# A change to a kernel

A Trainium2 kernel in raw Bass. Each change is traced through the code before it is run; then its result is given, and at the end why.

## The inputs

From the reference program:

~~~python
D_MODEL = 1024
BATCH = 1
SEQ = 256
DEPTH = 2
HEAD_DIM = 64
N_HEADS_TOTAL = D_MODEL // HEAD_DIM
N_HEADS_A = N_HEADS_TOTAL // 4
N_HEADS_B = N_HEADS_TOTAL // 4
N_HEADS_C = N_HEADS_TOTAL // 2
N_KV_C = N_HEADS_C // 4
N_IDX_HEADS = 4
IDX_DIM = HEAD_DIM
TOPK_MAX = 256
WINDOW = 128
BLOCK = 128
ROPE_THETA = 10000.0
NORM_EPS = 1e-6
MIX_WIDTH = N_HEADS_TOTAL * HEAD_DIM
D_FF = -(-8 * D_MODEL // (3 * 256)) * 256
_COLS = (N_HEADS_A * HEAD_DIM, HEAD_DIM, HEAD_DIM,
         N_IDX_HEADS * IDX_DIM, IDX_DIM, N_IDX_HEADS,
         N_HEADS_B * HEAD_DIM, N_HEADS_B * HEAD_DIM, N_HEADS_B * HEAD_DIM,
         N_HEADS_C * HEAD_DIM, N_KV_C * HEAD_DIM, N_KV_C * HEAD_DIM)
IN_COLS = sum(_COLS)
CTX_LEN = 256
GRID_W = 64
EPS = 1e-6
A_HEADS = 4
A_QK = 128
A_V = 256
A_WIDTH = A_HEADS * A_V
A_CHUNK = 64
F_BIAS_LO = 3.0
F_BIAS_HI = 6.0
B_HEADS = 8
B_QK = 64
B_V = 128
B_WIDTH = B_HEADS * B_V
B_QBLOCK = 128
ROPE_AXIS_DIM = B_QK // 2
C_GROUPS = 4
N_BRANCH = 3
def setup_inputs(seed=0):
    out = dict(first_inputs(seed))
    for name, value in second_inputs(seed + 1).items():
        if name != "x":
            out[name + "_2"] = value
    return out
def setup_inputs(seed=0):
    import zlib
    import numpy as np
    out = dict(_drawn_inputs(seed))
    spreads = {}
    factors = {'ln1': 3.11,
     'ln2': 6.24,
     'qn_a': 8.0,
     'kn_a': 8.0,
     'qn_c': 8.0,
     'kn_c': 8.0,
     'sinks': 8.0,
     'g_out': 5.735,
     'norm_w_2': 8.0,
     'b_ada_2': 3.649,
     'a_norm_w_2': 8.0,
     'q_norm_w_2': 8.0,
     'k_norm_w_2': 8.0,
     'lambda_q1_2': 8.0,
     'lambda_k1_2': 8.0,
     'lambda_q2_2': 6.339,
     'lambda_k2_2': 8.0,
     'subln_w_2': 8.0}
    for name, (base, spread) in spreads.items():
        noise = np.random.default_rng([zlib.crc32(name.encode()), seed]).standard_normal(out[name].shape)
        drawn = base * np.exp(spread * noise) if base else spread * noise
        out[name] = jnp.asarray(drawn.astype(out[name].dtype))
    for name, factor in factors.items():
        out[name] = (out[name] * factor).astype(out[name].dtype)
    return out
~~~

## The kernel

This version passes the check below. Parts that the changes do not touch are left out, as marked.

~~~python
import numpy as np
import concourse.bass as bass
from concourse import mybir
from contextlib import ExitStack
P = 128
T = 256
D = 1024
KC = D // P
DEPTH = 2
D_FF = 2816
FC = D_FF // P
BEGUN = 1
BIG = 1.0e30
GONE = -3.0e38
TOPK = T // 4
PLACE = (0, 2, 1, 3)
EPS = 1e-6
UNIT = KC * P
V_UNITS, QK_UNITS, WO_UNITS, FF_UNITS, DOWN_UNITS = 4, 16, KC, 2 * FC, 3 * KC
FIRST_UNITS = V_UNITS + QK_UNITS + WO_UNITS + FF_UNITS + DOWN_UNITS
SECOND = [("ag", 2), ("aqk", 8), ("av", 8), ("az", 8), ("ao", 8), ("amerge", 16),
          ("bq", 8), ("bk", 8), ("bv", 8), ("bz", 8), ("cu", 8), ("bmerge", 16),
          ("cz", 8), ("cmerge", 16), ("out", 8)]
SECOND_UNITS = sum(n for _, n in SECOND)
MOD1, MOD2 = 48, 24
STRIP = P // 4
GROUP = 4 * 4 * P
LAYER_GROUPS = MOD1 * P // GROUP
FIRST_GROUPS = DEPTH * LAYER_GROUPS
GROUPS = FIRST_GROUPS + DEPTH * MOD2 * P // GROUP
STEPS = GROUPS * KC
LEAD = KC
BESIDE = LAYER_GROUPS
LAYER_STEPS = (2 + BESIDE) * KC, 3 * KC
BESIDE_HALVES = 2 * BESIDE * KC
BESIDE_FIRST = 2 * (LEAD + 2 * KC)
IN_UNITS = V_UNITS + QK_UNITS
VALUES, QUERY_C, QUERY_A = 4, 10, 14
KEYS = (3, 2)
SWAPPED = (8, 9)
GAIN_OF = {2: 8, 3: 7, **{QUERY_C + i: 3 for i in range(4)}, QUERY_A: 0, QUERY_A + 1: 0}
ROPES = ((0, 2), (2, 1), (3, 2), (6, 2), (8, 2), (10, 2))
TURNS = len(ROPES)
KEY_ROPES = {2: 1}
INDEX_KEYS = (2, 5)
HEADS = {"c0": (6, (3, 4), 1, 4, 0), "c1": (8, (4, 3), 2, 6, 64), "a": (10, (5, 2), 0, 0, 128),
         "b": (12, 14, 3, 2, 256)}
SCORED = [(g, n) for g in ("b", "c0", "c1", "a") for n in range(2)]
SOFT = SCORED[2:]
TILES = [("c0", 0), ("b", 0), ("c0", 1), ("b", 1), ("c1", 0), ("c1", 1), ("a", 0), ("a", 1)]
PARITY = {"c0": 0, "b": 1, "c1": 0, "a": 1}
QK_STEPS, TURN_STEPS = 8, 8
# ... lines 53 to 60 stand in the diff
def _places(sizes):
    at, out = 0, {}
    for name, n in sizes:
        out[name] = at
        at += n
    return out, at
CONST, COMMON_W = _places([("ident", P), ("ones", P), ("heads", P)])
FIRST_CONST, FIRST_W = _places([("rot", P), ("cos", T), ("sin", T), ("causal", 2 * T), ("strict", 2 * T),
                                ("band", 2 * T)])
SECOND_CONST, SECOND_W = _places([("axrot", P), ("axcos", T), ("axsin", T), ("lower", P), ("upper", P),
                                  ("dft", 6 * P)])
CONST.update({k: COMMON_W + v for k, v in [*FIRST_CONST.items(), *SECOND_CONST.items()]})
CONST_W = COMMON_W + max(FIRST_W, SECOND_W)
PAR1, PAR1_W = _places([("ln1", KC), ("ln2", KC), ("bmod", MOD1), ("gain", 9), ("gout", KC),
                        ("sinks", 8)])
PAR2, PAR2_W = _places([("norm", KC), ("bada", MOD2), ("bif", 1), ("anorm", KC), ("qn", 1),
                        ("kn", 1), ("subln", 1)])
def constants():
    f = np.float32
    first, second = np.zeros((P, COMMON_W + FIRST_W), f), np.zeros((P, COMMON_W + SECOND_W), f)
    r = np.arange(P)
    def put(name, a):
        c = second if name in SECOND_CONST else first
        c[:a.shape[0], CONST[name]:CONST[name] + a.shape[1]] = a
    put("ident", np.eye(P, dtype=f))
    put("ones", np.ones((P, P), f))
    put("heads", (r[:, None] // 64 == r[None, :] // 64).astype(f))
    def rotation(half):
        m = np.zeros((P, P), f)
        for o in range(P):
            if o % (2 * half) < half:
                m[o + half, o] = -1.0
            else:
                m[o - half, o] = 1.0
        return m
    put("rot", rotation(32))
    put("axrot", rotation(16))
    inv = (1.0 / (f(10000.0) ** (np.arange(0, 64, 2, dtype=f) / f(64)))).astype(f)
    ang = inv[r % 32][:, None] * np.arange(T, dtype=f)[None, :]
    put("cos", np.cos(ang))
    put("sin", np.sin(ang))
    inv = (f(10000.0) ** (-np.arange(0, 32, 2, dtype=f) / f(32))).astype(f)
    t = np.arange(T)
    pos = np.where((r % 64 < 32)[:, None], (t // 64)[None, :], (t % 64)[None, :]).astype(f)
    ang = inv[r % 16][:, None] * pos
    put("axcos", np.cos(ang))
    put("axsin", np.sin(ang))
    q = (np.arange(2)[None, :, None] * P + r[:, None, None])
    s = np.arange(T)[None, None, :]
    put("causal", np.where(s <= q, 0, -BIG).astype(f).reshape(P, 2 * T))
    put("strict", np.where(s < q, 0, -BIG).astype(f).reshape(P, 2 * T))
    put("band", np.where((s <= q) & (q - s < 128), 0, -BIG).astype(f).reshape(P, 2 * T))
    put("lower", np.where(r[:, None] <= r[None, :], 0, -BIG).astype(f))
    put("upper", np.where(r[:, None] >= r[None, :], 0, -BIG).astype(f))
    angle = lambda freq: 2 * np.pi * ((r[:, None] * freq[None, :]) % T) / T
    even, odd = np.arange(P, 0, -2), np.arange(P - 1, 0, -2)
    rows, more = angle(even), angle(odd)
    zero = np.ones((P, 1))
    tables = [np.cos(rows), zero, np.sin(rows[:, 1:]), np.cos(more), np.sin(more)]
    for o in range(2):
        cols = angle(2 * r + o)
        tables += [np.cos(cols), np.sin(cols)]
    put("dft", (np.concatenate(tables, 1) / 16).astype(f))
    return first, second[:, COMMON_W:]
def build(nc, stream, mods, consts, consts2, par1, par2, lam, ccols, xT, ctxT, outT):
    f32, f32r, bf16 = mybir.dt.float32, mybir.dt.float32r, mybir.dt.bfloat16
    ALU, ACT, AX = mybir.AluOpType, mybir.ActivationFunctionType, mybir.AxisListType
    PER = FIRST_UNITS
    ctx = ExitStack()
    def sb(name, shape, dt=f32):
        return ctx.enter_context(nc.sbuf_tensor(name, shape, dt))
    def sem(name):
        return ctx.enter_context(nc.semaphore(name))
    C = sb("C", [P, CONST_W])
    XX = sb("XX", [P, KC, 2 * T])
    with nc.sbuf_tensor("ARF", [P, 16416], f32) as ARF:
        pass
    AR = sb("AR", [P, 16416], f32r)
    WH = sb("WH", [P, 4, KC, P], f32r)
    WL = sb("WL", [P, 4, KC, P], f32r)
    RAW = sb("RAW", [P, 4, KC // 2, P])
    P1 = sb("P1", [P, DEPTH, PAR1_W])
    P2 = sb("P2", [P, DEPTH, PAR2_W])
    CC = sb("CC", [P, 3, KC])
    CA = sb("CA", [P, 3, KC])
    CT = sb("CT", [P, 2, 3, KC])
    M1 = sb("M1", [P, DEPTH, MOD1])
    A1 = sb("A1", [P, DEPTH, 2, KC])
    M2 = sb("M2", [P, DEPTH, MOD2, 2])
    A2 = sb("A2", [P, DEPTH, KC, 2])
    COL = sb("COL", [P, 64])
    EPSC = sb("EPSC", [P, 2])
    UC = sb("UC", [P, 8, 4])
    LM = sb("LM", [P, 2 * DEPTH + 2 * DEPTH])
    LR = sb("LR", [P, 2, DEPTH])
    BC = sb("BC", [P, 2, 8])
    QN = sb("QN", [P, 3, 64])
    QV2 = M1[:, :, :].rearrange("p a b -> p (a b)")[:, 0:64]
    OC = P1[:, :, :].rearrange("p a b -> p (a b)")[:, 0:16 * KC].rearrange("p (i a b) -> p i a b", i=4, a=KC)
    with nc.sbuf_tensor("WORK", [P, 22528], f32) as WORK:
        pass
    WR = sb("WR", [P, 22528], f32r)
    def const(name, n=P):
        return C[:, CONST[name]:CONST[name] + n]
    ident, ones, heads = const("ident"), const("ones"), const("heads")
    X = XX[:, :, T:2 * T]
    H1 = AR[:, 0:2 * KC * T].rearrange("p (s k t) -> p s k t", s=2, k=KC)
    HID = AR[:, 2 * KC * T:2 * KC * T + 2 * FC * T].rearrange("p (s k t) -> p s k t", s=2, k=FC)
    OS = AR[:, 2 * KC * T:4 * KC * T].rearrange("p (s k t) -> p s k t", s=2, k=KC)
    def work(at, *shape, of=WORK):
        n = int(np.prod(shape))
        v = of[:, at:at + n]
        names = "abcd"[:len(shape)]
        if len(shape) > 1:
            v = v.rearrange(f"p ({' '.join(names)}) -> p {' '.join(names)}",
                            **{names[i]: shape[i] for i in range(len(shape))})
        return v
    F = work(0, QK_UNITS, T)
    V = work(4096, 2, 512)
    OT = work(5120, 2, 16, 64)
    VK, YK = work(5120, 3, T), work(5888, 3, T)
    SM = work(7168, 2, 4, T)
    PR = work(9216, 2, 4, T)
    SQK, SQQ = work(9216, 3, T), work(9984, 6, T)
    PT = work(11264, 2, 3, 4, P)
    RO, SN = work(11520, 2, 2, T), work(12544, 2, 2, T)
    WK = work(14336, 2, T)
    SQO = [work(at, T) for at in (14848, 14848 + T, 0, T)]
    PRX = [XX[:, 4 * n:4 * n + 4, 0:T] for n in range(2)]
# ... lines 190 to 196 stand in the diff
    MT = work(20992, 16, STRIP)
    CW = work(21504, KC, STRIP)
    RS = work(20480, 2, T)
    SQ = work(7168, KC, T)
    NX = work(9216, KC, T)
    STK = work(15360, 4, T)
    OSUM, OMS, OV, OY = (work(20480 + 32 * i, 2, 16) for i in range(4))
    BAND, IDB, SELB = (work(at, n).bitcast(bf16) for at, n in ((21760, T), (22016, STRIP * 2), (22080, T)))
    BAND, SELB = (x.rearrange("p (n t) -> p n t", n=2) for x in (BAND, SELB))
    QRS, QV = work(22336, 2, 3, 4), work(22360, 2, 3, 4)
    TOP = work(22384, 2, 8)
    H2 = AR[:, 0:8192].rearrange("p (s k t) -> p s k t", s=2, k=KC)
    Y2 = AR[:, 8192:16384].rearrange("p (s k t) -> p s k t", s=2, k=KC)
    YB = work(0, KC, 2 * T)
    KB = work(4096, KC, 2 * T)
    V2 = work(8192, 4, D)
    ACC = work(12288, KC, 2 * T)
    SQ2 = work(12288, KC, 2 * T)
    GT = work(12288, 2 * T)
    GI, GF, CF = work(12800, 2, 2 * T), work(13824, 2, 2 * T), work(14848, 2, 2 * T)
    QKH, QKL = (work(4096 * i, KC, 2 * T, of=WR) for i in range(2))
    VH = AR[:, 8192:8192 + 16 * (T + 2)].rearrange("p (b h c) -> p b h c", b=4, h=4)
    VL = AR[:, 12320:16416].rearrange("p (b h c) -> p b h c", b=4, h=4)
    HT = work(0, 4, 4, 2 * P)
    EBF, EBL = (work(8192, 2, 10, P, of=x) for x in (WORK, WR))
    CM, TG = work(8192, 2, 2 * T), work(10752, 2, 2 * T)
    G = work(12288, KC, 2 * T)
    CMX = work(16384, 2, 2 * T, of=WR)
    NMS, NMD = (work(17408 + 1024 * i, 2, 2 * T) for i in range(2))
    EBH = work(19456, 2, 10, P, of=WR)
    WASTE = work(10752, 4, 2 * P)
    EC, DEN = work(22272, 8, 4), work(22304, 4)
    MSQ, RSQ, VSQ = (work(22308 + 16 * i, 4, 4) for i in range(3))
    PICK = work(22402, 4, of=WR)
    NX2, RS2 = work(16384, KC, 2 * T), work(20480, 2, 2 * T)
    SG, SZ = work(20480, 2, 2 * T), work(21504, 2, 2 * T)
    SQB, RB = work(16384, 2, 2 * T), work(17408, 2, 2 * T)
    TC, TS = work(18432, 2, T), work(18944, 2, T)
    PB, WT = work(19456, 2, 2, 2 * T), work(21504, 2, 4, P)
    YS = work(21504, 2, 2 * T)
    FOLD, SINES = work(17408, 4, T), work(18432, 4, 2, P)
    VP = work(19456, 2, 2 * T)
    SZ2 = work(12288, KC, 2 * T, of=ARF)
    SQH = work(16384, 2, 2 * T)
    LAM, LT = work(11264, DEPTH, 4, 64), work(11776, 2, DEPTH, 64)
    PS = ctx.enter_context(nc.psum_tensor("PS", [P, 8, 512], f32))
    consts_in, consts2_in = sem("consts_in"), sem("consts2_in")
    c_in, common_in, x_in, later_in = sem("c_in"), sem("common_in"), sem("x_in"), sem("later_in")
    raw_full = [sem(f"raw_full{i}") for i in range(4)]
    hi_done = sem("hi_done")
    lo_done = [sem("lo_done_dve"), sem("lo_done_pool")]
    unit_done = sem("unit_done")
    bank_read = [sem(f"bank_read{i}") for i in range(4)]
    mod_full = [sem(f"mod_full{i}") for i in range(4)]
    raw_far = [sem(f"lead_full_then_raw_far{h}") for h in range(4)]
    lead_full = raw_far + [sem(f"lead_full{h}") for h in range(8, 2 * LEAD)]
    mod_used, group_read, mods_ready = (sem(n) for n in ("mod_used", "group_read", "mods_ready"))
    dve_chain, act_chain = sem("dve_chain"), sem("act_chain")
    cexp, cact = sem("cexp"), sem("cact")
    sq_done, sum_done, rstd_done = sem("sq_done"), sem("sum_done"), sem("rstd_done")
    sq_added, ctx_sq, ctx_added = sem("sq_added"), sem("ctx_sq"), sem("ctx_added")
    nx_done, nhi_done, norm_done = sem("nx_done"), sem("nhi_done"), sem("norm_done")
    ms_done, mr_done, rx_done, k_normed = sem("ms_done"), sem("mr_done"), sem("rx_done"), sem("k_normed")
    stats_done, qs_read, qs_done, band_done, sel_done = (
        sem(n) for n in ("stats_done", "qs_read", "qs_done", "band_done", "sel_done"))
    index_done, index_read, stick_read = sem("index_done"), sem("index_read"), sem("stick_read")
    sticks, c_spread = sem("sticks"), sem("c_spread")
    mod_read = sem("mod_read")
    rot_done, cosd, rot_read = sem("rot_done"), sem("cosd"), sem("rot_read")
    rope_done = sem("rope_done")
    scores, masked, exped = sem("scores"), sem("masked"), sem("exped")
    turned, pt_ready, pv_done, o_read = sem("turned"), sem("pt_ready"), sem("pv_done"), sem("o_read")
    o_summed = sem("o_summed")
    bl, bq = sem("bl"), sem("bq")
    osum, ors, o_scaled, o_turned, ohi, olo = (sem(n) for n in ("osum", "ors", "o_scaled", "o_turned", "ohi", "olo"))
    ffsig, ffhi, ff_done = sem("ffsig"), sem("ffhi"), sem("ff_done")
    out_done = sem("out_done")
    lam_r, lam_e, swapped = sem("lam_r"), sem("lam_e"), sem("swapped")
    gprep, gdve, gexp, gturn, uc_done = (sem(n) for n in ("gprep", "gdve", "gexp", "gturn", "uc_done"))
    st_done, nm_full, nms = (sem(n) for n in ("st_done", "nm_full", "nms"))
    qk_hi, v_hi, cm_hi, cm_done = (sem(n) for n in ("qk_hi", "v_hi", "cm_hi", "cm_done"))
    ehi, elo, heads_sq, heads_rs, heads_normed, heads_turned = (
        sem(n) for n in ("ehi", "elo", "heads_sq", "heads_rs", "heads_normed", "heads_turned"))
    nmd, decayed, weighted, num_done, post_done = (sem(n) for n in ("nmd", "decayed", "weighted", "num_done", "post_done"))
    q2_read, q2_root, swap_read, prx = (sem(n) for n in ("q2_read", "q2_root", "swap_read", "prx"))
    sq2, sum2, var2, root2, on2, ot2 = (sem(n) for n in ("sq2", "sum2", "var2", "root2", "on2", "ot2"))
    o_sig = sem("o_sig")
    sig_done, gated, yhi, y_done = (sem(n) for n in ("sig_done", "gated", "yhi", "y_done"))
    c_copied, acc_done, ahi, a_done = (sem(n) for n in ("c_copied", "acc_done", "ahi", "a_done"))
    pms, prs, pscaled, prot, pcos, psin, p_done = (
        sem(n) for n in ("pms", "prs", "pscaled", "prot", "pcos", "psin", "p_done"))
    s2, mx2, ex2, w2, t2, wt2, pv2, ob2 = (sem(n) for n in ("s2", "mx2", "ex2", "w2", "t2", "wt2", "pv2", "ob2"))
    f1, f1_read, f2, f2_read, f_copied = (sem(n) for n in ("f1", "f1_read", "f2", "f2_read", "f_copied"))
    block = ctx.enter_context(nc.Block())
    total = DEPTH * PER + DEPTH * SECOND_UNITS
    class Chain:
        def __init__(self, eng, s):
            self.eng, self.s, self.n = eng, s, 0
        def __call__(self, ins):
            ins.then_inc(self.s, 1)
            self.n += 1
        def wait(self):
            self.eng.wait_ge(self.s, self.n)
    def earlier(u):
        layer = (FIRST_UNITS - DOWN_UNITS + KC) // 4
        done = min(u // FIRST_UNITS, DEPTH)
        return done * layer + (u - done * FIRST_UNITS) // 4
    def evicted(eng, u):
        eng.wait_ge(bank_read[u % 4], earlier(u) + 1)
    INDEX = PS[:, 5:7, :].rearrange("p a (b t) -> p (a b) t", b=2)
    def banks(n):
        return PS[:, 2 * n:2 * n + 2, :].rearrange("p a (b t) -> p (a b) t", b=2)
    def exchange(u):
        return u < DEPTH * PER and u % PER in SWAPPED
    def prepared(n):
        return n - sum(1 for l in range(DEPTH) for x in SWAPPED if l * PER + x < n)
# ... lines 313 to 319 stand in the diff
        skipped = (u - prepared(u)) // 2
        if not widened(u):
            return u // 2 + 1 - skipped - (WIDE_TURNS if u >= WIDE_END else 0)
        turn = (u - WIDE_FROM) // 4 + 1
        return 1 + turn if u % 4 >= 2 else WIDE_FROM // 2 - skipped + turn
    def raw_wait(eng, u, half, units_on=0):
        eng.wait_ge(raw_signal(u, half), 16 * raw_uses(u) + (4 if widened(u) else 8) * units_on)
    def order(group):
        return group if group < LAYER_GROUPS else group - BESIDE
    def by_head(x):
        return x.rearrange("p (a b) -> p b a", a=2)
    def looped(eng, base, count, step, body):
        with eng.Fori(0, count // step) as i:
            for j in range(step):
                body(i, j)
    def stages(l):
        at, out = DEPTH * FIRST_UNITS + l * SECOND_UNITS, {}
        for name, n in SECOND:
            out[name] = at
            at += n
        return out
    def cover(d, c, l):
        low = 2 * l
        if d == 0:
            return [(max(c, low), 4)]
        found = {0: [(0, 1), (2, 4)], 1: [(0, 4)], 2: [(2, 3)], 3: [(2, 4)]}[c]
        return [(max(a, low), b) for a, b in found if b > low]
    def beyond(d, c, l):
        out = []
        for a, b in cover(d, c, l):
            if a <= c < b:
                out += [(a, c), (c + 1, b)]
            else:
                out.append((a, b))
        return [(a, b) for a, b in out if a < b]
    def tiles(l):
        return [(h, n) for h in range(8) for n in range(2 * l, 4)]
    def tile_base(l):
        return 32 * l
    def parts(l):
        return range(l, 2)
    def block_pairs(l):
        return range(2 * l, 4, 2)
    def pair_bank(e, a, l):
        return 0 if e == 7 and a == 2 and l == 0 else 4
    def pairs_past(e, a, l):
        return 16 * l + (2 - l) * e + (a // 2 - l)
    def per_head(l):
        return 4 - 2 * l
    def unit_cuts(l):
        return [(0, KC)] if l else [(0, 3), (3, 6), (6, KC)]
    def pieces(f, l):
        parts, last = unit_cuts(l), 8 * per_head(l) - 1
        if f < 0:
            return [(0, p) for p in range(len(parts))]
        begun = {1 + (x - 1) * last // 7: x for x in range(1, 8)}
        return [(begun[f - p], p) for p in range(len(parts)) if f - p in begun]
    def ended(f, l):
        return [x for x, p in pieces(f, l) if p == len(unit_cuts(l)) - 1]
    def ended_since(f, steps, l):
        return ended(f - steps, l) if f >= steps else []
    def fourier_items(l):
        return [(p, y) for p in parts(l) for y in range(4)], 8 * l, 8 + 16 * l
    def summed(i, l):
        h, r = divmod(i - 3, per_head(l))
        return [h - 1] if r == 0 and h >= 1 else []
    def turned_to(h):
        return (4, 6, 7, 5)[h % 4]
    def cells(d, l):
        return {x: n for n, x in enumerate((c, a) for c in range(4) for y, z in cover(d, c, l) for a in range(y, z))}
    def score_at(c, a, l):
        if l:
            return c * 2 * P + (a - 2) * P
        return c * 4 * P + a * P if c < 2 else (c + 2) * 2 * P + (a - 2) * P
    def score_runs(d, l):
        runs = []
        for (c, a), n in cells(d, l).items():
            at = score_at(c, a, l)
            if runs and runs[-1][1] + runs[-1][2] * P == at:
                runs[-1][2] += 1
# ... lines 400 to 403 left out
    def second_pe(pe, feature_unit, token_pair, units_begun):
        def layer(l):
# ... lines 406 to 460 left out
            def numerator(e, first):
# ... lines 462 to 466 left out
                elif past:
                    pe.wait_ge(post_done, past)
                for a in range(first, first + 2):
                    bank = pair_bank(e, first, l) + a - first
                    from_ = [c for c in range(4) if (c, a) in at]
                    for i, c in enumerate(from_):
                        begin, end = i == 0, i == len(from_) - 1
# ... lines 474 to 476 left out
                        last = pe.matmul(PS[:, bank, 0:T + 2], low, VH[:, c, h, :], start=False, stop=end)
# ... lines 478 to 603 left out
            def piece(x, begin, end):
# ... lines 605 to 611 left out
                for k in range(begin, end):
# ... lines 613 to 615 left out
                if end == KC:
# ... lines 617 to 677 left out
    def second_pool(pool, lows, first):
# ... lines 679 to 688 left out
        for l in range(DEPTH):
            st = stages(l)
            lows(first, st["bq"] + 4)
            for x in range(8):
                lows(st["bq"] + x + 4, st["bq"] + x + 5)
                cosine(l, x)
            for x in range(8):
                lows(st["bk"] + x + 4, st["bk"] + x + 5)
# ... lines 697 to 701 left out
        lows(first, total)
    def second_act(act, done, next_high, high_half, exponentials, sigmoids, gate_functions, inverse_root, chain, root, squared):
        def layer(l):
# ... lines 705 to 707 left out
            root(RS2[:, 1, :], PS[:, 6, :], 1.0 / D, rstd_done)
# ... lines 709 to 733 left out
            def halves(b):
                def body(j):
# ... lines 736 to 739 left out
                    elif j % 2:
# ... lines 741 to 1004 left out
    def second_dve(dve, done, next_low, refine, chain, refined, squares_added):
        def layer(l):
# ... lines 1007 to 1009 left out
            refined(RS2[:, 1, :], RS2[:, 0, :], PS[:, 6, :], 1.0 / D)
# ... lines 1011 to 1178 left out
            def lows(name, count=8):
                b = st[name]
                looped(dve, b, count, 4, lambda i, j: next_low(b, i, j))
# ... lines 1182 to 1365 left out
            for i, (p, y) in enumerate(items):
                dve.wait_ge(f_copied, copied + len(items) + i + 1)
                bank = PS[:, 4 + i % 4, :].rearrange("p (o t) -> p o t", o=2)
                rows = YB[:, 2 * y:2 * y + 2, p * T:(p + 1) * T]
                cosines, sines = (x.rearrange("p o (a b) -> p o a b", a=2)
                                  for x in (bank[:, :, 0:P], SINES[:, i % 4, :, :]))
                after = rows[:, :, P:T].rearrange("p o (b a) -> p o a b", a=2)
                until = rows[:, :, 1:P + 1][:, :, ::-1].rearrange("p o (b a) -> p o a b", a=2)
                chain(dve.tensor_tensor(after, cosines, sines, ALU.add))
                dve.tensor_copy(rows[:, :, 0:1], bank[:, :, P:P + 1])
                chain.wait()
                dve.tensor_tensor(until, cosines, sines, ALU.subtract).then_inc(f2_read, 1)
            dve.wait_ge(f2_read, past + len(items))
            z_gate("cz", 2)
            def acc_low(k):
                dve.wait_ge(ahi, l * KC + k + 1)
                dve.tensor_tensor(H2[:, 1, k, t0:], ACC[:, k, t0:], H2[:, 0, k, t0:].bitcast(f32),
                                  ALU.subtract).then_inc(a_done, 1)
            merge("cmerge", 2, acc_low)
            b = st["out"]
            def residual(i, j, squares=False):
                bank, k = (b + j) % 4, 4 * i + j
                if squares and k >= 2:
                    squares_added(idx + 1, k - 1, SQ2[:, 0, :], SQ2[:, k - 1, :])
                done(b, i, j)
                for p in parts(l):
                    x = XX[:, bass.ds(4 * i + j, 1), p * T:(p + 1) * T]
                    ins = dve.scalar_tensor_tensor(x, PS[:, bank:bank + 1, p * T - t0:(p + 1) * T - t0],
                                                   M2[:, l, bass.ds(4 * i + (16 + j), 1), 1 - p], x, ALU.mult, ALU.add)
                ins.then_inc(bank_read[bank], 1)
                next_low(b, i, j)
            if l == DEPTH - 1:
                for i in range(2):
                    for j in range(4):
                        residual(i, j)
            else:
                for i in range(2):
                    for j in range(4):
                        residual(i, j, True)
        dve.wait_ge(consts2_in, 16)
        for l in range(DEPTH):
            layer(l)
    def finish(sp):
        for k in range(KC):
            u = stages(DEPTH - 1)["out"] + k
            sp.wait_ge(bank_read[u % 4], earlier(u) + 1)
        sp.dma_start(outT, X).then_inc(out_done, 16)
        sp.wait_ge(out_done, 16)
    @block.sync
    def _(sp):
        def modulation(s):
            for half in range(2):
                modulation_half(2 * s + half)
        def modulation_half(h):
            half = mods[h // 2, :, 2 * (h % 2):2 * (h % 2) + 2, :]
            beside = h - BESIDE_FIRST
            if 2 * LEAD <= h and beside < 4:
                sp.wait_ge(mod_used, h - 3)
            elif 4 <= beside < BESIDE_HALVES + 4:
                sp.wait_ge(mod_read, beside - 3)
            elif beside >= 0:
                sp.wait_ge(mod_used, h - BESIDE_HALVES - 3)
            if 4 <= h < 2 * LEAD:
                sp.dma_start(LEADING[h], half).then_inc(lead_full[h - 4], 16)
            else:
                sp.dma_start(GRING[:, h % 4, :, :], half).then_inc(mod_full[h % 4], 16)
        def unit(v, i=0):
            for half in range(2):
                g = 2 * v + half
                if g >= 4:
                    behind = 3 if WIDE_FROM + 2 <= v < WIDE_END + 2 or exchange(v - 2) else 1
                    sp.wait_ge(lo_done[half], 4 * i + prepared(v - behind))
                cut = slice(half * KC // 2, (half + 1) * KC // 2)
                sp.dma_start(raw(v, half), stream[4 * i + v, :, cut, :]).then_inc(raw_signal(v, half), 16)
        def units(first, end):
            with sp.Fori(0, (end - first) // 4) as i:
                for j in range(4):
                    unit(first + j, i)
        def halves_behind(l, v):
            first = 0 if l == 0 else KC * (2 + BESIDE)
# ... lines 1446 to 1455 stand in the diff
            halves = [2 * (LEAD + first + x) + half for x in steps for half in range(2)]
            return halves + [BESIDE_FIRST + n + 4 for n, at in enumerate(BESIDE_AT) if l * PER + v == ff + at + 9]
        sp.dma_start(CC[:, :, :], ccols).then_inc(c_in, 16)
        for s in range(2):
            modulation(s)
        sp.dma_start(C[:, 0:COMMON_W], consts[:, 0:COMMON_W]).then_inc(common_in, 16)
        sp.dma_start(X, xT).then_inc(x_in, 16)
        sp.dma_start(P1[:, :, :], par1).then_inc(common_in, 16)
        for s in range(2, LEAD - 2):
            modulation(s)
        for v in range(2):
            unit(v)
        for s in range(LEAD - 2, LEAD):
            modulation(s)
        for l in range(DEPTH):
            for v in range(PER):
                if (l or v >= 4) and v not in SWAPPED:
                    unit(l * PER + v)
                for h in halves_behind(l, v):
                    modulation_half(h)
                if l == 0 and v == 1:
                    for x in (2, 3):
                        unit(x)
                    sp.dma_start(C[:, COMMON_W:COMMON_W + FIRST_W], consts[:, COMMON_W:]).then_inc(consts_in, 16)
                if l == 0 and v == IN_UNITS + WO_UNITS + 1:
                    sp.dma_start(P2[:, :, :], par2).then_inc(later_in, 16)
                if l == DEPTH - 1 and v == IN_UNITS + WO_UNITS + 8:
                    sp.wait_ge(turned, 8 * DEPTH)
                    sp.dma_start(XX[:, :, 0:T], ctxT).then_inc(later_in, 16)
                    sp.wait_ge(pv_done, 8 * DEPTH)
                    sp.dma_start(LAM, lam).then_inc(later_in, 16)
        u = DEPTH * PER
        units(u, total)
        finish(sp)
    @block.gpsimd
    def _(pool):
        def cosine(l, r):
            at, chunks = ROPES[r]
            if r in KEY_ROPES:
                pool.wait_ge(k_normed, 2 * l + KEY_ROPES[r])
            else:
                for u in range(at, at + chunks):
                    evicted(pool, l * PER + (u if u < VALUES else u + V_UNITS))
            if r == 0 and l == 0:
                pool.wait_ge(consts_in, 16)
            if r >= 2:
                pool.wait_ge(rope_done, TURNS * l + r - 1)
            cos = const("cos", T)[:, None, :].broadcast_to([P, chunks, T])
            pool.tensor_tensor(RO[:, r % 2, 0:chunks, :], F[:, at:at + chunks, :], cos, ALU.mult).then_inc(cosd, 1)
        cut = slice(KC // 2, KC)
        def low(u, i=0):
            pool.wait_ge(hi_done, 8 * i + (2 * prepared(u) + 2))
            pool.tensor_tensor(WL[:, u % 4, cut, :], raw(u, 1),
                               WH[:, u % 4, cut, :].bitcast(f32), ALU.subtract).then_inc(lo_done[1], 1)
        def lows(first, end):
            rounds = (end - first) // 4
            if rounds:
                with pool.Fori(0, rounds) as i:
                    for u in range(first, first + 4):
                        low(u, i)
            for u in range(first + 4 * rounds, end):
                low(u)
        def hidden(l, first):
            with pool.Fori(0, FF_UNITS // 4) as i:
                for j in range(4):
                    low(first + j, i)
                    if j % 2:
                        pool.wait_ge(ffhi, 2 * i + (l * FC + j // 2 + 1))
                        chunk = bass.ds(2 * i + j // 2, 1)
                        pool.tensor_tensor(HID[:, 1, chunk, :], GATE[:, 2:3, :], HID[:, 0, chunk, :].bitcast(f32),
                                           ALU.subtract).then_inc(ff_done, 1)
        first = 0
        for l in range(DEPTH):
            base, end = l * PER, l * PER + IN_UNITS + 4
            lows(first, base + 4)
            for x in range(IN_UNITS):
                if x + 4 not in SWAPPED:
                    low(base + x + 4)
                for r, after in enumerate((1, 4, 11, 13, 15, 17)):
                    if x == after:
                        cosine(l, r)
            if l == DEPTH - 1:
                pool.wait_ge(o_read, 8 * DEPTH)
                pool.dma_start(C[:, COMMON_W:COMMON_W + SECOND_W], consts2).then_inc(consts2_in, 16)
            lows(end, end + WO_UNITS)
            hidden(l, end + WO_UNITS)
            first = end + WO_UNITS + FF_UNITS
        second_pool(pool, lows, first)
    @block.tensor
    def _(pe):
        def modulate(s):
            group, k = s // KC, s % KC
            if k == 0 and group:
                pe.wait_ge(group_read, order(group))
                if group == FIRST_GROUPS:
                    pe.wait_ge(cact, 3)
            for half in range(2):
                h = 2 * s + half
                if 4 <= h < 2 * LEAD:
                    pe.wait_ge(lead_full[h - 4], 16)
                else:
                    pe.wait_ge(mod_full[h % 4], 16 * (h // 4 + 1 if h < 4 else h // 4 + 2 - LEAD // 2))
                ring = LEADING[h] if h < 2 * LEAD else GRING[:, h % 4, :, :]
                for x in range(2):
                    at = (2 * half + x) * STRIP
                    if group < FIRST_GROUPS:
                        still = CA[:, 0, k:k + 1].broadcast_to([P, STRIP])
                    else:
                        still = CW[:, k, :]
                    last = pe.matmul(PS[at:at + STRIP, 7, :], still, ring[:, x, :],
                                     start=(k == 0), stop=(k == KC - 1))
                last.then_inc(mod_used, 1)
        def unit_wait(base, i, j):
            u = base + j
            for half in range(2):
                pe.wait_ge(lo_done[half], 4 * i + prepared(u + 1))
            if u >= 4:
                pe.wait_ge(bank_read[u % 4], i + earlier(u))
            return u
        def feature_unit(base, i, j, moving, n, ready=None, bank=None):
            u = unit_wait(base, i, j)
            for k in range(KC):
                if ready is not None:
                    pe.wait_ge(ready[0], ready[1] + k + 1)
                out = PS[:, u % 4 if bank is None else bank, 0:n]
                pe.matmul(out, WH[:, u % 4, k, :], moving[:, 0, k, :], start=(k == 0), stop=False)
                pe.matmul(out, WH[:, u % 4, k, :], moving[:, 1, k, :], start=False, stop=False)
                last = pe.matmul(out, WL[:, u % 4, k, :], moving[:, 0, k, :], start=False, stop=(k == KC - 1))
            last.then_inc(unit_done, 1)
        def units_begun(group, index, between=None):
            for u, moving, n in group:
                unit_wait(u, 0, 0)
            for k in range(KC):
                pe.wait_ge(nhi_done, index * KC + k + 1)
                for u, moving, n in group:
                    out = PS[:, u % 4, 0:n]
                    pe.matmul(out, WH[:, u % 4, k, :], moving[:, 0, k, :], start=(k == 0), stop=False)
                    pe.matmul(out, WL[:, u % 4, k, :], moving[:, 0, k, :], start=False, stop=False)
            for x, (u, moving, n) in enumerate(group):
                for k in range(KC):
                    if x == 0:
                        pe.wait_ge(norm_done, index * KC + k + 1)
                    last = pe.matmul(PS[:, u % 4, 0:n], WH[:, u % 4, k, :], moving[:, 1, k, :], start=False,
                                     stop=(k == KC - 1))
                last.then_inc(unit_done, 1)
                if x == 0 and between is not None:
                    between()
        def token_pair(base, i, j, still, first, end, ready=None, only=None):
            u, half = base + j, (end - first) // 2
            blocks = range(end - first) if only is None else [only]
            for part in range(2):
                pe.wait_ge(lo_done[part], 4 * i + prepared(u + 2))
            for x in (u, u + 1):
                if x >= 4:
                    pe.wait_ge(bank_read[x % 4], i + earlier(x))
            for b in blocks:
                at = (b % half) * 2 * P
                out = PS[:, (u + b // half) % 4, at:at + 2 * P].rearrange("p (a c) -> p a c", a=2)
                cut = slice((first + b) * P, (first + b + 1) * P)
                both = slice(u % 4, u % 4 + 2)
                for k in range(KC):
                    if ready is not None:
                        pe.wait_ge(ready[0], ready[1] + k + 1)
                    pe.matmul(out, still[:, 0, k, cut], WH[:, both, k, :], start=(k == 0), stop=False)
                    pe.matmul(out, still[:, 0, k, cut], WL[:, both, k, :], start=False, stop=False)
                    last = pe.matmul(out, still[:, 1, k, cut], WH[:, both, k, :], start=False,
                                     stop=(k == KC - 1))
            if end - first - 1 in blocks:
# ... lines 1624 to 1639 left out
        def first_layer(l):
            base = l * PER
# ... lines 1642 to 1724 left out
            for x in range(IN_UNITS):
                if x in (VALUES, VALUES + 2):
                    token_pair(base, 0, x, H1, 0, 2)
                elif x == 0:
                    units_begun([(base + y, H1, T) for y in range(BEGINNING[l])], 2 * l)
                elif x in SWAPPED:
                    swap_window(x)
                elif x >= BEGINNING[l] and not VALUES < x < VALUES + 4:
# ... lines 1733 to 1758 left out
            def score(i):
# ... lines 1760 to 1765 left out
                elif i < 4:
# ... lines 1767 to 1842 left out
            looped(pe, b, WO_UNITS, 4, lambda i, j: feature_unit(b, i, j, OS, T, (olo, l * KC)))
# ... lines 1844 to 1852 left out
            b2, at = b + WO_UNITS, at + NORM_STEPS
            for j in range(2 * FF_STEPS):
                if j == 0:
                    units_begun([(b2 + y, H1, T) for y in range(3)], 2 * l + 1)
                elif j > 2:
# ... lines 1858 to 1871 left out
    def _(act):
# ... lines 1873 to 1918 left out
        def norm(l, half):
# ... lines 1920 to 1923 left out
            root(RS[:, 1, :], PS[:, 6, 0:T], 1.0 / D, rstd_done)
# ... lines 1925 to 1935 left out
        def first_layer(l):
            base = l * PER
# ... lines 1938 to 1944 left out
            for x in range(IN_UNITS):
# ... lines 1946 to 1950 left out
                elif x in GAIN_OF:
# ... lines 1952 to 1958 left out
                elif x in SWAPPED:
# ... lines 1960 to 2052 left out
            b = base + IN_UNITS
# ... lines 2054 to 2063 left out
            b2 = b + WO_UNITS
# ... lines 2065 to 2101 left out
    def _(dve):
# ... lines 2103 to 2141 left out
        def norm(l, half):
            dve.wait_ge(rstd_done, 2 * l + half + 1)
            refined(RS[:, 1, :], RS[:, 0, :], PS[:, 6, 0:T], 1.0 / D)
# ... lines 2145 to 2175 left out
        def scales(l, first, end):
            for half in range(2):
                s = 24 * half + KC
                if first <= s and s + KC <= end:
# ... lines 2180 to 2223 left out
        def first_layer(l):
            base = l * PER
# ... lines 2226 to 2291 left out
            for x in range(IN_UNITS):
# ... lines 2293 to 2349 left out
            def end(name, n):
# ... lines 2351 to 2378 left out
            end("c0", 0)
            begin("c1", 0)
            highest()
            end("c0", 1)
# ... lines 2383 to 2387 left out
            end("c1", 0)
            heads_sum(1)
            begin("a", 0)
            end("c1", 1)
# ... lines 2392 to 2394 left out
            end("a", 0)
            heads_sum(4)
            end("a", 1)
# ... lines 2398 to 2426 left out
            b = base + IN_UNITS
# ... lines 2428 to 2435 left out
            b2 = first = b + WO_UNITS
# ... lines 2437 to 2516 left out
def _weights(a):
    total = DEPTH * (FIRST_UNITS + SECOND_UNITS)
# ... lines 2519 to 2525 left out
    for l in range(DEPTH):
# ... lines 2527 to 2531 left out
        put(np.concatenate([np.zeros((D, len(SWAPPED) * P), np.float32), qc, qa, qb, kb], 1))
        put(a["w_o"][l])
        both = np.stack([a["w_gate"][l].reshape(D, FC, P), a["w_up"][l].reshape(D, FC, P)], 2)
        put(both.reshape(D, 2 * D_FF))
# ... lines 2536 to 2541 left out
    for l in range(DEPTH):
# ... lines 2543 to 2545 left out
        g = np.zeros((D, 2 * P), np.float32)
# ... lines 2547 to 2549 left out
        put(np.stack([aq.reshape(D, 4, P), ak.reshape(D, 4, P)], 2).reshape(D, D))
# ... lines 2551 to 2553 left out
        def pairs(i, out):
            m = mg[:, i * D:(i + 1) * D].reshape(D, KC, P)
            put(np.stack([m, out.reshape(D, KC, P)], 2).reshape(D, 2 * D))
# ... lines 2557 to 2562 left out
        at_pair = np.arange(D).reshape(4, P, 2).transpose(0, 2, 1).reshape(-1)
# ... lines 2564 to 2569 left out
def _modulations(a):
# ... lines 2571 to 2573 left out
    rows = np.ascontiguousarray(a["w_mod"][1].T).reshape(BESIDE * KC, 2, P, D).transpose(0, 2, 1, 3)
# ... lines 2575 to 2579 left out
def _parameters(a):
    p1 = np.zeros((P, DEPTH, PAR1_W), np.float32)
    p2 = np.zeros((P, DEPTH, PAR2_W), np.float32)
    def put(dst, places, l, name, v):
        dst[:, l, places[name]:places[name] + v.shape[1]] = v
# ... lines 2585 to 2613 left out
def kernel(**inputs):
# ... lines 2615 to 2624 left out
    return r.results[0]["outT"].transpose(1, 0, 2).reshape(D, T).T[None]
~~~

## The check

Each version is built for the chip and then run in the instruction-level simulator with its race detector on. The run must end, and the outputs must be finite and agree with the reference within bounds. A version can fail by a data race, a semaphore race, a deadlock, NaN or inf, wrong values, a read of memory that it has not written, or a refusal by the build. The simulator fills memory that was never written with NaN and refuses most reads of bytes that still belong to an earlier tile.

## Change 1, to the kernel above

~~~diff
--- before.py
+++ after.py
@@ -53,8 +53,9 @@
 BEGINNING = (2, 3)
 NORM_STEPS, WAITING_STEPS = 2, 3
 FF_STEPS = KC
-WIDE_FROM, WIDE_TURNS = IN_UNITS + WO_UNITS + 4, (FIRST_UNITS - IN_UNITS - WO_UNITS) // 4
-WIDE_END = FIRST_UNITS + 4
+WIDE_FROM, WIDE_END = 4, FIRST_UNITS + IN_UNITS + WO_UNITS + 4
+WIDE_TURNS = (WIDE_END - WIDE_FROM) // 4
+FAR_FROM, FAR_END = IN_UNITS + WO_UNITS + 4, FIRST_UNITS + 12
 IN_FF = 30
 BESIDE_AT = [3 + n * 41 // IN_FF for n in range(IN_FF)] + [
     FF_UNITS + n * 18 // (BESIDE_HALVES - IN_FF) for n in range(BESIDE_HALVES - IN_FF)]
@@ -190,7 +191,8 @@
     GATE = work(15360, 4, T)
     GRING = work(16384, 4, 2, 4 * P)
     GFLAT = work(16384, 4, D)
-    RAWS = [RAW[:, g, :, :] for g in range(4)] + [work(2 * D + g * 4 * P, KC // 2, P) for g in range(4)]
+    FAR = [work(2 * D + g * 4 * P, KC // 2, P) for g in range(4)]
+    BESIDE_H1 = [work(8192 + g * 4 * P, KC // 2, P, of=ARF) for g in range(4)]
     CB, UNREAD = work(0, D), work(D, D)
     LEADING = [GRING[:, h, :, :] for h in range(4)] + [
         work(at, 2, 4 * P) for at in (*range(0, 7168, 1024), *range(11264, 16384, 1024))]
@@ -313,7 +315,10 @@
     def widened(u):
         return WIDE_FROM <= u < WIDE_END
     def raw(u, half):
-        return RAWS[(2 * u + half) % (8 if widened(u) else 4)]
+        g = (2 * u + half) % 4
+        if not widened(u) or u % 4 < 2:
+            return RAW[:, g, :, :]
+        return (FAR if FAR_FROM <= u < FAR_END else BESIDE_H1)[g]
     def raw_signal(u, half):
         return (raw_far if widened(u) and u % 4 >= 2 else raw_full)[(2 * u + half) % 4]
     def raw_uses(u):
@@ -1446,10 +1451,10 @@
             ff, spent = IN_UNITS + WO_UNITS, QK_STEPS + TURN_STEPS
             steps = []
             if v < IN_UNITS + 5:
-                places = (0, 0, 5, 7, 13, 15, IN_UNITS + 3, IN_UNITS + 3) if l else (
-                    5, 7, 9, 11, 13, 15, IN_UNITS + 3, IN_UNITS + 3)
+                places = (0, 0, 7, 9, 15, 17, IN_UNITS + 4, IN_UNITS + 4) if l else (
+                    7, 10, 11, 13, 15, 17, IN_UNITS + 4, IN_UNITS + 4)
                 steps = [x for x, at in enumerate(places) if v == at and at]
-            elif v == IN_UNITS + 5:
+            elif v == IN_UNITS + 7:
                 steps = list(range(QK_STEPS, spent + NORM_STEPS))
             elif l:
                 steps = [x for x in range(spent + NORM_STEPS, LAYER_STEPS[1]) if v == ff + 2 * (x - spent) - 1]
~~~

### Trace

1. The hunks.
- Constants: `WIDE_FROM` 32→4, `WIDE_END` 100→128, `WIDE_TURNS` 17→31; new `FAR_FROM, FAR_END` = 32, 108 (`PER` = 96, `IN_UNITS` = 20). Touches `widened`, `raw_signal`, `raw_uses`, `behind`.
- Buffers: `RAWS` goes; `FAR` = WORK 2048..4096; new `BESIDE_H1` = ARF 8192..10240.
- `raw`: widened units with `u % 4 >= 2` land in `FAR` for 32..107, else in `BESIDE_H1`.
- `halves_behind`: modulation halves are issued behind later units; the batch at v = 25 moves to v = 27.

2. Which units land where. `unit` skips `SWAPPED` 8, 9, 104, 105.
- `BESIDE_H1`: 6, 7, 10, 11, …, 30, 31 and 110, 111, …, 126, 127.
- `FAR`: 34 … 107, adding 102, 103, 106, 107 to the old set.

3. `raw_full` counts. For u ≥ 128: `u // 2 + 1 - skipped - 31`. At u = 128: 65 − 2 − 31 = 32.
- Loads on `raw_full[0]` before it: units 0, 2, then 4, 8, …, 124 (31) less 8 and 104 = 31. Unit 128 is the 32nd. It agrees.
- Widened: u = 4 gives 2 − 0 + 1 = 3 (0, 2, 4). u = 12 gives 2 − 1 + 3 = 4. u = 108 gives 2 − 2 + 27 = 27, and 2 + 27 − 2 loads = 27.

4. `raw_far` counts. `1 + turn`: u = 6 waits for 32, the lead load plus its own. u = 126 waits for 16·32.
- Can unit 6's increments on `raw_far[0]` meet `pe.wait_ge(lead_full[h - 4], 16)` for h = 4..7? Unit 6 issues after `lo_done >= prepared(3)`.
- `halves_behind(0, 5)` is now empty, since the first place is 7. Before the change v = 5 held step 0, but unit 6 was then on `raw_full`.
- `unit_wait` for low(4) reuse is not in SP's wait. `sp.wait_ge(lo_done[half], prepared(6 - 3))` = 3 means lows 0..2, written into WL slots 0..2 with no earlier PE reader.
- The high of unit 2 comes from ACT, whose lines are left out. Whether ACT has passed a PE modulation result (`mods_ready`, `group_read`) by then is not visible.
- Lead halves 4..7 belong to s = 2, 3, issued before unit 0. SP has no wait on them before unit 6: `modulation_half` with h < 16 and `beside` negative takes `2 * LEAD <= h` false, then `4 <= beside` false, then `beside >= 0` false.
- So the printed lines allow this: lead half 4 and unit 6 half 0 share a semaphore, and PE's wait for 16 is not ordered before the second increment.
- The Trainium skill, "DMA: Bandwidth & Descriptors", warns that two DMAs in flight on one semaphore can fill each other's count. The suspicion stays open.

5. Slot reuse waits. `behind = 3` for 6 ≤ v < 130, or for `exchange(v - 2)`.
- v = 4 and 5: behind 1, `prepared(3)` = 3 covers unit 2 on the same RAW slot.
- v = 12: `prepared(9)` = 8 covers lows up to 7, so unit 4's slot is free.
- v = 10: `prepared(7)` = 7 covers unit 6.
- v = 128: `prepared(125)` covers unit 124. v = 130: behind 1 covers 128.
All closed by that line.

6. `BESIDE_H1` against AR. `ARF` is opened and closed just before `AR`, so they alias.
- `H1` = 0..4096, `OS` = 4096..8192, `HID` = 4096..15360. `BESIDE_H1` overlaps only `HID`.
- Layer 0: the last use is unit 31, read by low(31) before `hidden(0, …)` starts at unit 32. The HID writes follow FF matmul results of units ≥ 28.
- Is HID chunk 16..23 (8192..10240) written after low(31)? It needs unit 28 + 32 = 60, whose low follows low(31) through `lo_done`. Closed.
- Layer 1: the first write is unit 110, after `prepared(107)` = 103, that is lows up to 106.
- Low(106) overwrites WL slot 2, so high(106) follows PE finishing unit 102, which follows the down units 72..95 that read HID. PE order closes it, given ACT's unseen slot wait.

7. `FAR` against `F`. `F = work(0, QK_UNITS, T)`; FAR is F chunks 8..15.
- New loads 102, 103, 106, 107 are read by lows. Low(107) is issued at x = 7 (`low(base + x + 4)`).
- F chunks 8, 9 come from x = 12, 13 (`u + V_UNITS`), units 108 and 109, evicted after PE ran them, after `lo_done >= prepared(u + 1)`, which covers 107. Closed.
- SWAPPED x = 8, 9 map to chunk 4, outside FAR.
- `SQO` and `CB`, `UNREAD` lie below 2048.
- `LEADING` covers 0..7168, but FAR starts at unit 34, long after the lead.

8. SP order and deadlock, layer 0. Step x is h = 16 + 2x, and waits `mod_used >= h - 3`.
- Places: 7, 10, 11, 13, 15, 17, 24, 24, all under `v < 25`. Steps 8..17 come at v = 27.
- PE needs step x at some point of `first_layer` whose lines are left out. SP issuing later can block only if SP sits in a unit wait that depends on PE passing that step.
- With four more staging slots, unit v waits on low(v − 4), which needs PE at v − 8. Before, it waited on low(v − 2), PE at v − 6.
- Old place 5: load issued once PE passed unit −1. New place 7: also −1. Old 7 → PE 1; new 10 → PE 2, but 9 is skipped, so v = 9 would have waited only as unit 7 did.
- For v = 10: `prepared(7)` needs low(6), so PE has finished unit 2. The old v = 7 needed low(5), PE unit 1. The old step 2 at v = 9 waited only as unit 7; the new one at 11 needs low(7), PE unit 3.
- If PE runs `modulate` for step 1 before unit 2, or step 2 before unit 3, SP and PE wait on each other. `BEGINNING[0]` = 2 and the PE placement is left out, so this cannot be settled.
- Steps 3..5: old 11 needed low(7) (`exchange(9)`), new 13 needs `prepared(10)` = 8, low(7): the same. Old 13 → low(11), new 15 → low(11). Old 15 → 13, new 17 → 13.
- Steps 6, 7: old 23 → low(21), new 24 → low(20), earlier. The batch: old 25 → 23, new 27 → 23.

9. Layer 1. Old 5 and 7 needed lows 99, 101; new 7 and 9 need low 99 (`prepared(100)`), and 9 adds no unit wait. 13 → 15 and 15 → 17 are equal, as in step 8. No new dependency.

10. Operands. `BESIDE_H1` is f32 SBUF, shape [P, 4, P], legal as an SP DMA target without cast and as a GpSimd input. It is written by the DMA under the ARF name and read under the same name. No space grows.

11. Weighing. The counts, slot reuse and the two aliasings close on printed lines. Two points stay open: the shared `raw_far` semaphore at unit 6 (step 4), and the tighter dependency of steps 1 and 2 in layer 0 (step 8). Units 0 and 1 need the modulated norm from the lead, but the printed lines do not show that lows 0..2 need a PE result, so they do not show that `lo_done >= 3` implies PE passed `lead_full[0]`. In the printed lines, unit 6's increment is unordered with that wait, and this is met first. The forecast is a semaphore race; a deadlock or a pass rests on unseen lines.

Verdict before the run: it fails with a semaphore race (chance of passing: 33 in 100).

### Result

The version failed with a data race.

~~~text
RaceCondition: Single-core race (core 0)
WRITE(AR) without proper synchronization with prior op READ(ARF) which is Pool instruction #41, but this WRITE is only synchronized with Pool instructions through #40.
Prior Instruction I-1261 :  PL TensorTensor wait:S[hi_done]>=R[Pool_tmp_1258] out=[dt.float32r@WL_set+3584:[[4096, 128], [1, 512]]] in=[dt.float32@ARF_set+9728:[[16416, 128], [1, 512]], dt.float32@WH_set+3584:[[4096, 128], [1, 512]]] op=AluOpType.subtract  update:S[lo_done_pool]++1
Current Instruction I-1284 :  PL TensorTensor out=[dt.float32r@AR_set:R[Pool_tmp_1297][[16416, 128], [1, 256]]] in=[dt.float32@WORK_set+15872:[[22528, 128], [1, 256]], dt.float32@AR_set:R[Pool_tmp_1291][[16416, 128], [1, 256]]] op=AluOpType.subtract  update:S[ff_done]++1
~~~

## Trying a fix

The message sets Pool's read of `ARF` 9728..10240, the second half of a unit in `WH` slot 3, against Pool's write `HID[:, 1, chunk, :]`. `HID` starts at 4096 and one part holds 22 × 256 = 5632 elements, so part 1 starts at 9728. Step 6 numbered its chunks 0 and 1 as late chunks 22 and 23. Chunk 0 needs only units 28 and 29; `units_begun` also includes 30, and `unit_wait` then counts lows through 30. That fits synchronization through #40, with low(31) as #41. `BESIDE_H1` with the new `WIDE_FROM` set this off, and unit 127 repeats it in layer 1. Pool's program order is not completion. Pool must see low(first - 1) complete before `hidden` writes; `prepared(first)` gives exactly that count in both layers and keeps the buffer in place.

~~~diff
--- before.py
+++ after.py
@@ -1522,4 +1522,5 @@
                 low(u)
         def hidden(l, first):
+            pool.wait_ge(lo_done[1], prepared(first))
             with pool.Fori(0, FF_UNITS // 4) as i:
                 for j in range(4):
~~~

The wait asks for 30 increments before unit 32 and 124 before unit 128, which are all the Pool lows issued by then. It cannot block on its own, since those lows depend on nothing later in Pool's stream, and uncounted increments follow it. No space changes. The remaining risk is layer 1: unit 110's first load over old `HID`, the longer use of `FAR`, and the moved modulation steps. The printed edges appear to order them, so passing is more likely. Chance of passing: 77 in 100.

The patched version passed the check.

The run confirms that ordering the `hidden` writes behind low(first - 1) clears the race in both layers; the patched version was not run on a chip. The patch cures the fault for the check. It keeps the whole change but gives up an overlap: low(32) and low(33) also wait, though chunk 0's write alone needs it in the first trip. The wait could stand just before that write (not run). Step 6's argument that unit 110's load follows the last reads of the old `HID` rests on ACT's slot wait, which is left out, so the edges it names do not show it on printed lines alone; the passing run bears it out.

## Why change 1 failed

By the message, Pool queue order alone does not count as synchronisation. Before the change `raw` never pointed into AR, so no late staged read lay under `HID`. A chip is likely unharmed (not run). Both operands span 128 partitions from 0, so the same Q7 core does both accesses, and the Trainium skill, "GPSIMD Engine Reference", has each core finish its share before its next instruction.

On a chip. Only the checker objects to this; by the code and the pages no harm to the result on a chip follows (not run).

The trace in hindsight. Step 6 reached the pair and closed it wrongly: it treated `HID` as one run of chunks. The printed `rearrange` and the single `ffhi` wait in `hidden` showed otherwise. Step 11 carried the error on when it said that both aliasings close on printed lines.

Steps 4 and 11 ranked the shared `raw_far` semaphore first on ACT lines that are left out. The patched version keeps unit 6 on `raw_far`, and the checker did not object. The deadlock of step 8 did not occur there either.

Step 9 is false on one load: old place 5 (v = 101 < 102) had `behind` 3, so it needed low(97), not low(99). The move to place 7 therefore does add a later wait, against "No new dependency". Step 7 is wrong in one detail: two of the four `SQO` views start at 14848 and 15104, not below 2048, though they still lie outside `FAR`. Step 5 gives v = 5 the wait of v = 4: it is `prepared(4)` = 4 and covers unit 3, so that reuse is closed too, and unit 6, issued behind it, follows lows 0..3. Step 6 is also wrong that `BESIDE_H1` overlaps only `HID`: `Y2` and `VH` start at AR 8192 as well; the patched version keeps that overlap and passed.

To carry over. When a staging buffer is placed over a multi-axis view of an aliased tensor, convert its range into every index of that view, outer axis included. Then find the earliest writer of those indices and a semaphore chain from the last staged read to it. The checker asks for that chain, or an explicit drain between them, even when both accesses run on Pool over the same partitions.
